# A change to a kernel

A Trainium2 kernel in raw Bass. Each change is traced through the code before it is run; then its result is given, and at the end why.

## The inputs

From the reference program:

~~~python
D_MODEL = 1024
BATCH = 1
SEQ = 512
DEPTH = 4
N_MIXERS = 3
N_MLA_LAYERS = (DEPTH + 2) // 3
N_SWA_LAYERS = (DEPTH + 1) // 3
N_FOX_LAYERS = DEPTH // 3
BLOCK = 128
NEG_INF = -1e30
RMS_EPS = 1e-6
LN_EPS = 1e-5
DEEPNORM_ALPHA = (2 * DEPTH) ** 0.25
DEEPNORM_BETA = (8 * DEPTH) ** -0.25
MLA_HEADS = 16
MLA_NOPE_DIM = 64
MLA_ROPE_DIM = 32
MLA_V_DIM = 64
MLA_Q_RANK = 384
MLA_KV_RANK = 256
ROPE_THETA = 10000.0
MLA_WIDTH = MLA_HEADS * MLA_V_DIM
MLA_IN = MLA_Q_RANK + MLA_KV_RANK + MLA_ROPE_DIM + MLA_WIDTH
SWA_Q_HEADS = 16
SWA_KV_HEADS = 4
SWA_GROUP = SWA_Q_HEADS // SWA_KV_HEADS
SWA_HEAD_DIM = 64
WINDOW = 128
SWA_WIDTH = SWA_Q_HEADS * SWA_HEAD_DIM
SWA_KV_WIDTH = SWA_KV_HEADS * SWA_HEAD_DIM
SWA_IN = 2 * SWA_WIDTH + 2 * SWA_KV_WIDTH
FOX_HEADS = 16
FOX_HEAD_DIM = 64
FOX_WIDTH = FOX_HEADS * FOX_HEAD_DIM
FOX_IN = 4 * FOX_WIDTH + FOX_HEADS
DEPTH_2 = 1
HEAD_DIM = 64
MIX_WIDTH = D_MODEL
GROUP_WIDTH = MIX_WIDTH // 4
CONV_WIDTH = 3
IDX_HEADS = 8
def setup_inputs(seed=0):
    out = dict(first_inputs(seed))
    for name, value in second_inputs(seed + 1).items():
        if name != "x":
            out[name + "_2"] = value
    return out
def setup_inputs(seed=0):
    import zlib
    import numpy as np
    out = dict(_drawn_inputs(seed))
    spreads = {}
    factors = {'mla_q_norm': 8.0, 'mla_kv_norm': 8.0, 'swa_sinks': 7.72, 'g_ple_2': 23.548}
    for name, (base, spread) in spreads.items():
        noise = np.random.default_rng([zlib.crc32(name.encode()), seed]).standard_normal(out[name].shape)
        drawn = base * np.exp(spread * noise) if base else spread * noise
        out[name] = jnp.asarray(drawn.astype(out[name].dtype))
    for name, factor in factors.items():
        out[name] = (out[name] * factor).astype(out[name].dtype)
    return out
~~~

## The kernel

This version passes the check below. Parts that the changes do not touch are left out, as marked.

~~~python
from contextlib import ExitStack
import numpy as np
import concourse.bass as bass
from concourse import mybir
F32 = mybir.dt.float32
F32R = mybir.dt.float32r
I32 = mybir.dt.int32
ALU = mybir.AluOpType
ACT = mybir.ActivationFunctionType
P = 128
S = 512
T = S // P
D = 1024
KD = D // P
# ... lines 15 to 18 left out
NEG = -1e30
BIG = 1e32
HD = 64
HEADS = 16
GROUP = 4
ROPE = 32
# ... lines 25 to 27 left out
SCALE = float(HD) ** -0.5
# ... lines 29 to 32 left out
IDX_HEADS = 8
IDX_SCALE = (IDX_HEADS ** -0.5) * (64 ** -0.5)
TAKEN = -3e38
# ... lines 36 to 38 left out
RAW = 3
LEAD = 3
UNIT = 1024
CAUSAL_KEYS = [128, 256, 384, 512]
# ... lines 43 to 48 stand in the diff
def plan_units(w):
    units = []
    def tile(name, src, c0, n=P):
        units.append((name, KD, n, [(None, 0, n, reads(src, c0, c0 + n))], 0))
    def values(src, c0):
        for half in range(2):
            units.append(("v", KD // 2, 256, [(None, 0, 256, reads(src[half * 512:(half + 1) * 512, :], c0, c0 + 256))], 0))
    def rows(name, src, n, first=0):
        for k in range(first, first + n):
            units.append((name, 1, D, [(0, 0, D, src[k * P:(k + 1) * P, :])], 0))
    def mla(j):
        w_in, wq, wkv = w["mla_w_in"][j], w["mla_w_q_up"][j], w["mla_w_kv_up"][j]
# ... lines 61 to 64 left out
            tile("gate", w_in, QR + KVR + ROPE + i * P)
# ... lines 66 to 68 left out
        def rope(g):
# ... lines 70 to 108 left out
        tile("gate", swa, D + 512 + i * P)
# ... lines 110 to 120 left out
    for i in range(-1, 7):
        if 0 <= i < 5:
            fox_pair(i + 3)
        tile("gate", fox, 3 * D + HEADS + (i + 1) * P)
        if i in FOX_VALUES:
            values(fox, 2 * D + 256 * FOX_VALUES[i])
    rows("out", w["fox_w_out"][0], KD)
    mla(1)
# ... lines 129 to 150 stand in the diff
            tile("ff_up", w["w_gate_up_2"][0], D_FF + m * P)
        rows("down", w["w_down_2"][0], hi - lo, lo)
# ... lines 153 to 155 left out
def build(nc, w, consts, out):
    units = plan_units(w)
    ctx = ExitStack()
    with ctx:
# ... lines 160 to 163 left out
        XTh, XTl = sb("XTh", [P, KD, S], F32R), sb("XTl", [P, KD, S], F32R)
        OTh, OTl = sb("OTh", [P, KD, S], F32R), sb("OTl", [P, KD, S], F32R)
        QKh, QKl = sb("QKh", [P, 8, S], F32R), sb("QKl", [P, 8, S], F32R)
        AB = sb("AB", [P, 8192])
        x_tok = AB[:, 0:T * D].rearrange("p (t n) -> p t n", t=T)
        V = sb("V", [P, T, 256])
        VV = [V, sb("V_odd", [P, T, 256])]
        G = sb("G", [P, 8, S])
        PB = AB[:, T * D:8192]
        misc = sb("misc", [P, 1152])
        w_raw = sb("w_raw", [P, RAW, UNIT])
        w_hi, w_lo = sb("w_hi", [P, RING, UNIT], F32R), sb("w_lo", [P, RING, UNIT], F32R)
        ident = sb("ident", [P, P])
        zmask = sb("zmask", [P, S])
        ones = sb("ones", [P, P])
        otmp = sb("otmp", [P, S])
        mx, nb, rs, es, ri = (sb(n, [P, 2, 8]) for n in ("mx", "nb", "rs", "es", "ri"))
# ... lines 181 to 190 left out
        iw_t = sb("iw_t", [P, T - 1, IDX_HEADS])
        top8 = sb("top8", [P, 8])
        conv_w = sb("conv_w", [P, 2, 3])
        pool_s = sb("pool_s", [P, 2])
        rel_t = sb("rel_t", [BUCKETS + 1, 8])
        scratch = nc.dram_tensor("rel_scratch", [8, 33, REL_L], F32, kind="Internal").ap()
        x_spill = nc.dram_tensor("x_spill", [T, P, D], F32, kind="Internal").ap()
        banks = ctx.enter_context(nc.psum_tensor("banks", [P, 8, S], F32))
        bank = [banks[:, i, :] for i in range(8)]
# ... lines 200 to 208 left out
        HT = PB[:, 3072:4096]
# ... lines 210 to 218 left out
        g_hi = sem("g_hi")
        g_tmp = sem("g_tmp")
# ... lines 221 to 252 left out
        idx_s, idx_r, idx_f = sem("idx_s"), sem("idx_r"), sem("idx_f")
# ... lines 254 to 258 left out
        po_lo, po_hi = sem("po_lo"), sem("po_hi")
        x_out = sem("x_out")
        x_back = [sem(f"x_back{t}") for t in range(T)]
# ... lines 262 to 283 left out
        for u, unit in enumerate(units):
# ... lines 285 to 291 left out
        def groups_stored(eng, n):
            for b in range(2):
                if (n + 1 - b) // 2:
                    eng.wait_ge(bank_free[b], (n + 1 - b) // 2)
        class Head:
            def __init__(self, q, k, rows, vb, v, keys, scale, bias, dst, gate=None, sink=None, sel=False, packed=0):
                self.q, self.k, self.rows, self.vb, self.v, self.keys, self.scale = q, k, rows, VV[vb], v, keys, scale
                self.bias, self.dst, self.gate, self.sink, self.sel, self.p0 = bias, dst, gate, sink, sel, packed
                self.window = keys is WINDOW_KEYS
                self.at = [sum(keys[:t]) for t in range(T)]
                self.pn = [256, 256, 256, 128] if self.window else [512, 384, 256, 128]
                self.pt = [0, self.pn[0], self.pn[0] + self.pn[1] + 128, self.pn[0] + self.pn[1]]
            def score(self, b, t):
                return SB[b][:, self.at[t]:self.at[t] + self.keys[t]]
# ... lines 306 to 313 stand in the diff
                self.at = [sum(keys[:t]) for t in range(T)]
                self.pn = [256, 256, 256, 128] if self.window else [512, 384, 256, 128]
# ... lines 316 to 322 left out
            def score(self, b, x, t):
                return SBP[b][x][:, self.at[t]:self.at[t] + self.keys[t]]
            def s_col(self, t):
                ts = next(ts for ts in self.s_chunks if t in ts)
# ... lines 327 to 333 left out
        def mla_pairs():
            return [Pair(3 + i % 2, i % 3, i // 2 % 2, [(i % 2 * 2 + x) * HD for x in range(2)], CAUSAL_KEYS, MLA_SCALE,
                         lambda t, x: zmask[:, S - CAUSAL_KEYS[t]:S], (OTh, OTl, MLA_OUT[i]), gate=i,
                         rope=(QKl if i % 2 else QKh)[:, 5 + i // 2 % 2, :]) for i in range(HEADS // 2)]
        def swa_pairs():
            return [Pair(4 + i % 4, i // 2, 0, [i // 2 * HD] * 2, WINDOW_KEYS, SCALE,
                         lambda t, x: misc[:, 256 + 256 * x + (128 if t == 0 else 0):512 + 256 * x],
                         (OTh, OTl, i), gate=i, sinks=(2 * i, 2 * i + 1)) for i in range(HEADS // 2)]
        def fox_pairs():
# ... lines 343 to 357 stand in the diff
        TRI = PB[:, 3584:4096]
        REL_1H, REL_V = VV[1][0:BUCKETS + 1, :, :].rearrange("p a b -> p (a b)")[:, 0:REL_L], VV[1][HD:HD + 8, :, :].rearrange("p a b -> p (a b)")[:, 0:REL_L]
# ... lines 360 to 374 left out
        def _(pe):
            c = Count()
            def three(o, ah, al, bh, bl, first, last):
                nc.tensor.matmul(o, ah, bh, start=first, stop=False, skip_group_check=True)
                nc.tensor.matmul(o, ah, bl, start=False, stop=False, skip_group_check=True)
                return nc.tensor.matmul(o, al, bh, start=False, stop=last, skip_group_check=True)
            def unit(name):
                assert units[c.u][0] == name, (name, units[c.u][0])
                pe.wait_ge(lo_done, c.u + 1)
                h, l = view(w_hi, c.u, RING), view(w_lo, c.u, RING)
                c.u += 1
                return h, l
# ... lines 387 to 393 left out
            def released():
                gone.append((grp, c.g))
# ... lines 396 to 399 left out
            def tile(name, n0=0, src=(XTh, XTl)):
# ... lines 401 to 407 left out
                        weave()
                end(mm)
# ... lines 410 to 416 stand in the diff
                    ready[c.head + h] = c.g
            def pair_values(p):
                values()
                ready_pv[c.pair + p] = c.g
            def values(head=0):
                parts = [unit("v"), unit("v")]
                for half in range(2):
                    o = begin()
                    for t in (2 * half, 2 * half + 1):
                        ts = slice(t * P, (t + 1) * P)
# ... lines 427 to 434 left out
            def attention(heads, between=None):
# ... lines 436 to 486 left out
            def pair_attention(pairs, fill, ahead):
# ... lines 488 to 543 left out
                def mix(i):
# ... lines 545 to 551 left out
                    for j in range(T):
                        for x in range(2):
                            mm = nc.tensor.matmul(o[HD * x:HD * x + HD, j * P:j * P + pr.pn[j]],
                                                  pr.vb[:, j, pr.va[x]:pr.va[x] + HD],
# ... lines 556 to 561 stand in the diff
                    elif n == 1:
                        turn(i, 0, 1)
# ... lines 564 to 604 left out
            def mid(mm):
                mm.then_inc(w_mid, 1)
# ... lines 607 to 627 stand in the diff
                        if ahead and t < 2:
                            continue
# ... lines 630 to 633 left out
                        mm = row_step(k, t, src, part, k == 0 and (first or t == T - 1), False)
                    gone.append(mid(mm))
# ... lines 636 to 642 stand in the diff
                    for i in range(held):
                        if t == 0:
# ... lines 645 to 669 left out
            def of(*tiles):
                return lambda k, ts: (tiles[0][:, k, ts], tiles[1][:, k, ts])
# ... lines 672 to 684 left out
                tile("gate")
                tile("gate")
# ... lines 687 to 753 left out
                                tile("gate")
# ... lines 755 to 759 left out
                        tile("gate")
                    elif pos == 2 and i < 6 and i % 2 == 0:
                        query(i + 3)
                def src(k, ts):
                    return OTh[:, MLA_OUT[k], ts], OTl[:, MLA_OUT[k], ts]
# ... lines 765 to 781 left out
            def pair_tile(name, p):
                tile(name)
                ready_q[c.pair + p] = c.g
            def fill(i, pos):
                if pos == 0 and i == -2:
                    pair_tile("q", 0)
                    pair_tile("q", 1)
                elif pos == 1 and -1 <= i < 5:
                    pair_tile("q", i + 3)
                elif pos == 2 and -1 <= i < 7:
                    tile("gate")
# ... lines 793 to 807 left out
            def fill(i, pos):
# ... lines 809 to 828 left out
                    tile("gate")
                elif pos == 3 and i in FOX_VALUES:
                    pair_values(2 * FOX_VALUES[i])
            pair_attention(fox_pairs(), fill, lambda k: out_ahead("out", of(OTh, OTl), k))
# ... lines 833 to 883 stand in the diff
                    tile("ff_up")
                out_rows("down", hi - lo, lambda k, ts: (ff_dst[lo + k][0][:, ff_dst[lo + k][2], ts],
                                                         ff_dst[lo + k][1][:, ff_dst[lo + k][2], ts]),
                         first=lo == 0, last=lo > 0, turned=lambda t: HT, lag=2)
# ... lines 888 to 898 left out
            for k in range(KD - 2):
                part = unit("ple_gate")
# ... lines 901 to 946 left out
        def _(act):
# ... lines 948 to 960 left out
            def advance(n=1):
                for _ in range(n):
                    if not c.early:
                        split(c.u + LEAD)
                    c.early = False
                    c.u += 1
# ... lines 967 to 971 left out
            def group():
                act.wait_ge(grp, c.g + 1)
                c.g += 1
                return bank[PROJ + (c.g - 1) % 2]
            def stored(ins):
                ins.then_inc(bank_free[(c.g - 1) % 2], 1)
            def hi(dst, src, scale=1.0):
                nc.scalar.activation(dst, src, ACT.Copy, scale=scale).then_inc(g_hi, 1)
                c.hi += 1
            def pair(slot):
                o = group()
                hi(QKh[0:HD, slot, :], o[0:HD, :])
                hi(QKh[0:HD, slot + 1, :], o[HD:P, :])
# ... lines 985 to 989 left out
            def slots_free(i):
                if i >= 0:
                    act.wait_ge(s_done, 3 * (c.head + i + 1))
            def values(half, vb=0):
                o = group()
                stored(nc.scalar.activation(VV[vb][:, 2 * half:2 * half + 2, :], o[:, :].rearrange("p (t n) -> p t n", t=2), ACT.Copy))
            def value_units(vb=0):
                advance()
                for half in range(2):
                    values(half, vb)
                advance()
# ... lines 1001 to 1004 left out
            def from_tmp(dst, src=None):
                act.wait_ge(g_tmp, c.tmp + 1)
                c.tmp += 1
                hi(dst, otmp[:, :] if src is None else src)
# ... lines 1009 to 1109 left out
            def reload(src):
                if c.spill:
                    act.wait_ge(x_out, 16 * c.spill)
                for t in range(T):
                    act.dma_start(x_tok[:, t, :], src(t)).then_inc(x_back[t], 16)
            def turned_tile(t, save=False):
                ts = slice(t * P, (t + 1) * P)
                for half in range(2):
                    act.wait_ge(xt_done, c.xt + 1)
                    c.xt += 1
                    nc.scalar.activation(XTh[:, 4 * half:4 * half + 4, ts],
                                         bank[2 * t + half][:, :].rearrange("p (k n) -> p k n", k=4), ACT.Copy)\
                        .then_inc(xt_hi, 1)
                if save:
                    spill(t)
# ... lines 1125 to 1157 left out
                c.tile += 1
                rms(src)
# ... lines 1160 to 1166 stand in the diff
                        if y:
                            y_squares(t, last_saved)
                        else:
                            ln_deviation()
                    if 0 < t <= T:
                        x_squares(t - 1)
# ... lines 1173 to 1179 stand in the diff
                for n in range(4):
                    rows = slice(ROPE * n, ROPE * n + ROPE)
                    act.dma_start(COS[rows, :], consts["rope"][0:ROPE, :]).then_inc(rope_in[j], 16)
                    act.dma_start(SIN[rows, :], consts["rope"][ROPE:2 * ROPE, :]).then_inc(rope_in[j], 16)
            def mla(j):
# ... lines 1185 to 1189 left out
                def root(n, width):
                    o = group()
                    nc.scalar.activation(DV[n], o[:, :], ACT.Sqrt, bias=eps[:, 0:1], scale=1.0 / width).then_inc(rms_dev, 1)
# ... lines 1193 to 1200 left out
                act.wait_ge(g_hi, c.hi)
                for n in range(1, 4):
                    nc.scalar.activation(QKh[ROPE * n:ROPE * n + ROPE, 7, :], QKh[0:ROPE, 7, :].bitcast(F32), ACT.Copy).then_inc(kr_done, 1)
# ... lines 1204 to 1249 left out
                pair_attention(mla_pairs(), fill)
                groups_stored(act, c.g)
# ... lines 1252 to 1258 stand in the diff
                turned_tile(t)
            for u in range(LEAD):
# ... lines 1261 to 1265 left out
            act.dma_start(misc[:, 0:256], consts["window"]).then_inc(win_in, 16)
# ... lines 1267 to 1323 left out
            def pair_tile(slot):
                advance()
                hi(QKh[:, slot, :], group()[:, :])
# ... lines 1327 to 1364 left out
            nc.scalar.activation(PB[:, 3840:4096], zmask[:, 0:256], ACT.Copy).then_inc(own, 1)
# ... lines 1366 to 1370 left out
            for h in range(8):
                for q in range(4):
# ... lines 1373 to 1421 stand in the diff
            normed_tail(KD)
            for lo, hi_m in ((0, KF_A), (KF_A, KF)):
                for m in range(lo, hi_m):
# ... lines 1425 to 1428 left out
                    h, l, ch = ff_dst[m]
                    from_tmp(h[:, ch, :])
                if lo == 0:
                    advance(hi_m)
                    act.wait_ge(w_mid, mark["y3"])
                    for half in range(2):
                        nc.scalar.activation(Y3[:, half * S:half * S + S], bank[6 + half][:, :], ACT.Copy).then_inc(y3, 1)
# ... lines 1436 to 1446 left out
        def _(dve):
            c = Count()
            def link(ins):
                ins.then_inc(chain, 1)
                c.own += 1
                dve.wait_ge(chain, c.own)
            def group():
                dve.wait_ge(grp, c.g + 1)
                c.g += 1
                return bank[PROJ + (c.g - 1) % 2]
            def stored(ins):
                ins.then_inc(bank_free[(c.g - 1) % 2], 1)
            def lo(dst, src, h):
                c.hi += 1
                dve.wait_ge(g_hi, c.hi)
                return nc.vector.tensor_tensor(dst, src, h.bitcast(F32), ALU.subtract)
            def pair(slot):
                o = group()
                lo(QKl[0:HD, slot, :], o[0:HD, :], QKh[0:HD, slot, :])
                stored(lo(QKl[0:HD, slot + 1, :], o[HD:P, :], QKh[0:HD, slot + 1, :]))
# ... lines 1467 to 1473 left out
            def slots_free(i):
                if i >= 0:
                    dve.wait_ge(s_done, 3 * (c.head + i + 1))
# ... lines 1477 to 1570 left out
            def pair_attention(pairs, fill):
                a0, n_pairs = c.pair, len(pairs)
                t_first = [c.tch + 2 * len(pairs[0].t_chunks) * i for i in range(n_pairs)]
                def maxima(i, ch):
# ... lines 1575 to 1585 left out
                    for x in range(2):
                        if ch == 0 and i >= 2:
# ... lines 1588 to 1593 stand in the diff
                    c.sch += 1
                    if ch < len(pr.s_chunks) - 1:
# ... lines 1596 to 1605 left out
                def norm(i, x):
# ... lines 1607 to 1618 left out
                def mixed(i):
# ... lines 1620 to 1622 left out
                    h, l, ch = pr.dst
                    o = group()
                    src = o[:, :]
                    if pr.gate is not None:
                        groups_stored(dve, gate_at[pr.gate])
                        if a:
                            dve.wait_ge(po_lo, a)
                        stored(nc.vector.scalar_tensor_tensor(otmp[:, :], o[:, :], 0.5, G[:, pr.gate, :], ALU.mult, ALU.mult))
# ... lines 1631 to 1644 stand in the diff
                        fill(i, 3)
                    mixed(i)
                c.tch += 2 * len(pairs[0].t_chunks) * n_pairs
                c.pair += n_pairs
            def low(t):
                ts = slice(t * P, (t + 1) * P)
                for half in range(2):
# ... lines 1652 to 1654 left out
                    nc.vector.tensor_tensor(XTl[:, ks, ts], bank[2 * t + half][:, :].rearrange("p (k n) -> p k n", k=4),
                                            XTh[:, ks, ts].bitcast(F32), ALU.subtract).then_inc(xt_lo, 1)
            def tail(make, norm=None):
                lag = 2 if norm else 1
# ... lines 1659 to 1676 left out
            def ln_tail(i):
                xt0[0] = c.xt
                def make(t):
# ... lines 1680 to 1686 left out
                    ins = nc.vector.scalar_tensor_tensor(YT, x_tok[:, t, :], ALPHA, y_of(t), ALU.mult, ALU.add)
# ... lines 1688 to 1695 left out
                    ins = nc.vector.scalar_tensor_tensor(x_tok[:, t, :], YT, r, vec[1], ALU.mult, ALU.add)
# ... lines 1697 to 1701 left out
            def rms_tail(n, last_saved=False):
                xt0[0] = c.xt
                def make(t):
                    if t == 0:
# ... lines 1706 to 1711 stand in the diff
                        dve.wait_ge(y_done, c.tile)
                        nc.vector.tensor_tensor(YT, src, Y3, ALU.add).then_inc(y_sum, 1)
                        src = YT
                    r = inverse()
                    ins = nc.vector.scalar_tensor_tensor(YT, src, r, vec[0], ALU.mult, ALU.mult)
                    link(ins)
                    nc.vector.tensor_tensor(x_tok[:, t, :], x_tok[:, t, :], YT, ALU.add).then_inc(x_new, 1)
                tail(make, lambda t: h_norm(t, vec[1]))
            def mla(j):
                def scaled(n, lo, hi):
# ... lines 1722 to 1725 left out
                    for i in range(lo, hi):
                        nc.vector.scalar_tensor_tensor(G[:, 2 + i, :], G[:, 2 + i, :], qg[:, j, i:i + 1], DV[n],
                                                       ALU.mult, ALU.mult).then_inc(c_tmp, 1)
                def low_latent(i):
                    dve.wait_ge(c_hi, 5 * j + i + 1)
                    nc.vector.tensor_tensor(OTl[:, i, :], G[:, 2 + i, :], OTh[:, i, :].bitcast(F32), ALU.subtract).then_inc(c_lo, 1)
# ... lines 1732 to 1812 left out
            def fill(i, pos):
                if pos == 0 and i == -2:
                    query_pair(0)
                    query_pair(1)
                    dve.wait_ge(x_out, 16 * T)
                elif pos == 1 and -1 <= i < 5:
                    query_pair(i + 3)
                elif pos == 2 and -1 <= i < 7:
                    gate(i + 1)
                    gate_at[i + 1] = c.g
# ... lines 1823 to 1829 left out
            for t in range(T):
                ins = nc.vector.tensor_tensor(FZ[:, HEADS * t:HEADS * t + HEADS], FZ[:, HEADS * t:HEADS * t + HEADS], bf[:, :], ALU.add)
# ... lines 1832 to 1834 left out
            def pair_tile(slot):
                o = group()
                stored(lo(QKl[:, slot, :], o[:, :], QKh[:, slot, :]))
            def fill(i, pos):
                if i == -2:
                    if pos == 0:
# ... lines 1841 to 1844 left out
                        dve.wait_ge(g_hi, c.hi)
                        for ch, sc in ((7, 1.0 / SCALE), (6, -1.0 / SCALE)):
                            ins = nc.vector.scalar_tensor_tensor(OTl[0:HEADS, ch, :], o[0:HEADS, :], sc,
# ... lines 1848 to 1851 left out
                        dve.wait_ge(x_out, 16 * T * 2)
# ... lines 1853 to 1862 left out
                    c.g += 2
            pair_attention(fox_pairs(), fill)
# ... lines 1865 to 1910 stand in the diff
                stored(lo(OTl[:, cc, :], otmp[:, :], OTh[:, cc, :]))
            for b in range(3):
# ... lines 1913 to 1919 stand in the diff
                def doubled(dst, src, by):
                    link(nc.vector.tensor_tensor(dst[:, 16:528], src[:, 16:528], src[:, 16 - by:528 - by], ALU.add))
# ... lines 1922 to 1925 left out
                    doubled(b2, b1, 8)
                for b, rows in ((b1, slice(0, HD)), (b2, slice(HD, P))):
# ... lines 1928 to 1962 stand in the diff
                    c.g += 1
                    o = group()
                    groups_stored(dve, c.g - 1)
                    h, l, ch = ff_dst[m]
                    nc.vector.tensor_tensor(otmp[:, :], o[:, :], SG[m % 2], ALU.mult).then_inc(g_tmp, 1)
# ... lines 1968 to 1973 left out
            for t in range(T):
# ... lines 1975 to 1978 left out
                for half in range(2):
                    hs = slice(half * S, half * S + S)
                    ins = nc.vector.tensor_tensor(YT[:, hs], bank[2 * t + half][:, :], G[:, 2 * t + half, :], ALU.mult)
                link(ins)
                nc.vector.tensor_tensor(x_tok[:, t, :], x_tok[:, t, :], YT, ALU.add).then_inc(fin, 1)
# ... lines 1984 to 2015 left out
    zmask = np.zeros((P, S), f)
# ... lines 2017 to 2022 left out
    rope = np.concatenate([cos, cos, -sin, sin])
# ... lines 2024 to 2050 left out
    for group, names in ((w, {n: inputs[n] for n in _INS}), (consts, tables())):
# ... lines 2052 to 2059 left out
~~~

## The check

Each version is built for the chip and then run in the instruction-level simulator with its race detector on. The run must end, and the outputs must be finite and agree with the reference within bounds. A version can fail by a data race, a semaphore race, a deadlock, NaN or inf, wrong values, a read of memory that it has not written, or a refusal by the build. The simulator fills memory that was never written with NaN and refuses most reads of bytes that still belong to an earlier tile. The race detector takes semaphore waits and drains, with what follows from them, as order. Queue order serves between TensorE's matmuls and transposes, except in the row-tile case below; on another engine it does not order a compute instruction's write after an earlier compute instruction's read, whatever the distance. It also counts as data races, when nothing orders them, two engines on one PSUM bank and 32-partition quadrant, reads included; two matmuls from different row tiles of one tiling mode into one bank and quadrant; and two Pool instructions in which different Q7 cores both read or both write the same 16 partitions, the cores being counted from each operand's start partition. A wait on an engine's compute instruction covers its earlier compute instructions. Most reads of SBUF or PSUM bytes last written under another tensor's name are refused, padding included.

## Change 1, to the kernel above

~~~diff
--- before.py
+++ after.py
@@ -43,6 +43,7 @@
 WINDOW_KEYS = [128, 256, 256, 256]
 VF_PARTS = [(0, 3), (3, 6), (6, 8)]
 FOX_VALUES = {-1: 1, 2: 2, 5: 3}
+OUT_ORDER = (0, 1, 2, 3, 6, 7, 4, 5)
 MLA_OUT = [5, 6, 7, 3, 4, 0, 1, 2]
 def reads(src, c0, c1):
     return src[:, c0:c1].rearrange("(k p) n -> p k n", p=P)
@@ -129,22 +130,28 @@
     w_in = w["w_in_2"][0]
     cq, iq, ik, iw, dq = 1024, 1792, 2304, 2368, 2376
     ikv = reads(w_in, ik, ik + HD)
-    units.append(("ik", KD, P, [(None, 0, HD, ikv), (None, HD, HD, ikv)], 0))
-    tile("iw", w_in, iw, IDX_HEADS)
+    units.append(("ik", KD, HD + IDX_HEADS, [(None, 0, HD, reads(w_in, ik, ik + HD)),
+                                             (None, HD, IDX_HEADS, reads(w_in, iw, iw + IDX_HEADS))], 0))
     for i in range(4):
         tile("iq", w_in, iq + i * P)
     for c in range(2):
         for part in range(3):
             tile("conv", w_in, 256 * part + c * P)
-    for c in range(2):
-        tile("pool", w_in, 768 + c * P)
-    for base in (dq, cq):
-        for i in range(2):
-            tile("q", w_in, base + i * P)
-            tile("k", w_in, base + 256 + i * P)
-            if i == 0:
-                values(w_in, base + 512)
-    rows("out", w["w_out_2"][0], KD)
+    def rel_q(p):
+        tile("q", w_in, (dq, cq)[p // 2] + p % 2 * P)
+    def rel_k(p):
+        tile("k", w_in, (dq, cq)[p // 2] + 256 + p % 2 * P)
+    tile("pool", w_in, 768)
+    rel_q(0)
+    rel_k(0)
+    tile("pool", w_in, 768 + P)
+    values(w_in, dq + 512)
+    for p in range(1, 4):
+        rel_q(p)
+        rel_k(p)
+    values(w_in, cq + 512)
+    for k in OUT_ORDER:
+        units.append(("out", 1, D, [(0, 0, D, w["w_out_2"][0][k * P:(k + 1) * P, :])], 0))
     for lo, hi in ((0, KF_A), (KF_A, KF)):
         for m in range(lo, hi):
             tile("ff_gate", w["w_gate_up_2"][0], m * P)
@@ -306,8 +313,8 @@
             def tiles(self, j):
                 return range(j, min(j + 2, T) if self.window else T)
         class Pair:
-            def __init__(self, q, k, vb, va, keys, scale, bias, dst, gate=None, sinks=None, rope=None, aug=None):
-                self.rope, self.aug = rope, aug
+            def __init__(self, q, k, vb, va, keys, scale, bias, dst, gate=None, sinks=None, rope=None, aug=None, sel=False):
+                self.rope, self.aug, self.sel = rope, aug, sel
                 self.q, self.k, self.vb, self.va, self.keys, self.scale = q, k, VV[vb], va, keys, scale
                 self.bias, self.dst, self.gate, self.sinks = bias, dst, gate, sinks
                 self.window = keys is WINDOW_KEYS
@@ -343,15 +350,16 @@
             return [Pair(i % 3, 3 + i % 3, i // 2 % 2, [(i % 2 * 2 + x) * HD for x in range(2)], CAUSAL_KEYS, SCALE,
                          lambda t, x: zmask[:, S - CAUSAL_KEYS[t]:S], (OTh, OTl, i), gate=i,
                          aug=(QKl if i // 2 % 2 else QKh, ROPE * (i % 2), i // 2)) for i in range(HEADS // 2)]
-        def rel_heads():
-            return [Head(i % 4, 4 + i % 4, HD, i // 4, i % 4 * HD, CAUSAL_KEYS, SCALE,
-                         lambda t, h=(i + 4) % 8: G[:, h, S - CAUSAL_KEYS[t]:S],
-                         (OTh, OTl, (6, 4)[i // 4] + i % 4 // 2, HD * (i % 2)), sel=i >= 4) for i in range(8)]
+        def rel_pairs():
+            return [Pair(p, 4 + p, 1 - p // 2, [(p % 2 * 2 + x) * HD for x in range(2)], CAUSAL_KEYS, SCALE,
+                         lambda t, x, p=p: G[:, (2 * p + x + 4) % 8, S - CAUSAL_KEYS[t]:S],
+                         (OTh, OTl, (6, 7, 4, 5)[p]), sel=p >= 2) for p in range(4)]
         SEL = [None, misc[:, 0:256], misc[:, 256:640], misc[:, 640:1152]]
         WORK = SEL
-        RELU = [PB[:, 896:1408], PB[:, 1408:1920]]
-        CONV_A, CONV_H, CONV_Y = PB[:, 1920:2432], PB[:, 2446:2960], PB[:, 2976:3488]
-        POOL_B = [PB[:, 1920:2448], PB[:, 2448:2976], PB[:, 2976:3504]]
+        RELU = [PB[:, S * i:S * i + S] for i in range(4)]
+        IW = PB[HD:HD + IDX_HEADS, 0:S]
+        CONV_A, CONV_H, CONV_Y = PB[:, 2048:2560], PB[:, 2574:3088], PB[:, 3104:3616]
+        POOL_B = [PB[:, 2048:2576], PB[:, 2576:3104], PB[:, 3104:3632]]
         POOL_W = [PB[:, 3840 + P * c:3840 + P * (c + 1)] for c in range(2)]
         FZ, FA, FE = (AB[:, 5120 + T * HEADS * i:5120 + T * HEADS * (i + 1)] for i in range(3))
         FT = AB[:, 5312:5312 + T * HEADS].rearrange("p (t h) -> p t h", t=T)
@@ -410,7 +418,7 @@
                 weave()
                 released()
             ready, ready_v = {}, {}
-            ready_q, ready_pv, ready_rope = {}, {}, {}
+            ready_q, ready_pv, ready_rope, mixed_at = {}, {}, {}, {}
             def head_tile(name, *heads):
                 tile(name)
                 for h in heads:
@@ -556,6 +564,7 @@
                                                   PTP[x][:, pr.pt[j]:pr.pt[j] + pr.pn[j]], start=(j == 0), stop=(j == T - 1),
                                                   skip_group_check=True)
                     end(mm)
+                    mixed_at[a] = c.g
                 def step(i, n):
                     if n == 0:
                         turn(i, 0, 0)
@@ -607,21 +616,26 @@
                 c.sq += 1
                 return (w_mid, c.sq)
             begun = []
-            def out_ahead(name, src, k):
+            def out_ahead(name, src, k, chunk_at=None):
                 pe.wait_ge(ps_free, c.sch)
-                pe.wait_ge(po_lo, c.pair + k + 1)
+                if chunk_at:
+                    groups_stored(pe, chunk_at(k))
+                else:
+                    pe.wait_ge(po_lo, c.pair + k + 1)
                 begun.append(unit(name))
                 for t in range(2):
                     row_step(k, t, src, begun[k], k == 0, False)
                     weave()
-            def out_rows(name, n, src, first=True, last=True, turned=None, lag=1):
+            def out_rows(name, n, src, first=True, last=True, turned=None, lag=1, chunk_at=None):
                 paired = bool(begun)
                 if not begun:
                     groups_stored(pe, c.g)
                 held = RING if last else 0
                 for k in range(n - held):
                     ahead = k < len(begun)
-                    if paired:
+                    if chunk_at:
+                        groups_stored(pe, chunk_at(k))
+                    elif paired:
                         pe.wait_ge(po_lo, c.pair - KD + k + 1)
                     part = begun[k] if ahead else unit(name)
                     for t in range(T):
@@ -636,7 +650,9 @@
                 if not last:
                     return
                 begun.clear()
-                if paired:
+                if chunk_at:
+                    groups_stored(pe, chunk_at(n - 1))
+                elif paired:
                     pe.wait_ge(po_lo, c.pair)
                 parts = []
                 for t in range(T):
@@ -833,51 +849,63 @@
             out_rows("out", KD, of(OTh, OTl), turned=lambda t: x_tok[:, t, :])
             mla(1)
             tile("ik")
-            h, l = unit("iw")
+            at_ik = c.g
+            tile("iq", n0=P)
+            tile("iq", n0=P)
             o = begin()
+            groups_stored(pe, at_ik)
             for t in range(1, T):
-                for k in range(KD):
-                    ts = slice(t * P, (t + 1) * P)
-                    mm = three(o[:, IDX_HEADS * (t - 1):IDX_HEADS * t], XTh[:, k, ts], XTl[:, k, ts],
-                               h[:, k, :], l[:, k, :], k == 0, k == KD - 1)
+                mm = nc.tensor.transpose(o[:, IDX_HEADS * (t - 1):IDX_HEADS * t], IW[:, t * P:(t + 1) * P],
+                                         ident[HD:HD + IDX_HEADS, HD:HD + IDX_HEADS])
             end(mm)
-            released()
-            for i in range(4):
-                tile("iq", n0=P)
-            groups_stored(pe, c.g)
-            for t in range(1, T):
-                for h in range(IDX_HEADS):
-                    n = c.idx
-                    if n >= 2:
-                        pe.wait_ge(idx_r, n - 1)
-                    r = slice(HD * (h % 2), HD * (h % 2) + HD)
-                    qs = slice((t - 1) * P, t * P)
-                    keys = CAUSAL_KEYS[t]
-                    three(bank[n % 2][:, 0:keys], QKh[r, h // 2, qs], QKl[r, h // 2, qs],
-                          QKh[r, 4, 0:keys], QKl[r, 4, 0:keys], True, True).then_inc(idx_s, 1)
-                    c.idx += 1
-            for cc in range(2):
-                for part in range(3):
-                    tile("conv")
-            for cc in range(2):
-                tile("pool")
+            tile("iq", n0=P)
+            tile("iq", n0=P)
+            def idx_block(n):
+                t, h0 = 1 + n // 2, n % 2 * 4
+                keys = CAUSAL_KEYS[t]
+                qs = slice((t - 1) * P, t * P)
+                if n == 0:
+                    groups_stored(pe, c.g)
+                else:
+                    pe.wait_ge(idx_r, 4 * n)
+                for half in range(2):
+                    for p, (qp, kp) in enumerate(((QKh, QKh), (QKh, QKl), (QKl, QKh))):
+                        for x in range(2):
+                            r = slice(HD * x, HD * x + HD)
+                            mm = nc.tensor.matmul(bank[2 * half + x][:, 0:keys], qp[r, h0 // 2 + half, qs], kp[r, 4, 0:keys],
+                                                  start=p == 0, stop=p == 2, skip_group_check=True)
+                    mm.then_inc(idx_s, 1)
+            def pooled(cc):
                 o = begin()
                 pe.wait_ge(pool_d, cc + 1)
                 if cc == 0:
                     pe.wait_ge(pool_in, 80)
                 end(nc.tensor.matmul(o[:, :], POOL_W[cc], POOL_B[0][:, 16:528], start=True, stop=True))
-            def between(i):
-                if i < GROUP:
-                    h, step = i + GROUP, i % GROUP
-                    if step % 2 == 0:
-                        head_tile("q", h, h + 1)
-                        head_tile("k", h, h + 1)
-                    elif step == 1:
-                        values(h - 1)
-            for i in range(GROUP):
-                between(i - GROUP)
-            attention(rel_heads(), between)
-            out_rows("out", KD, of(OTh, OTl), turned=lambda t: HT, lag=2)
+            for n in range(6):
+                idx_block(n)
+                tile("conv")
+            tile("pool")
+            pair_tile("q", 0)
+            pooled(0)
+            pair_tile("k", 0)
+            tile("pool")
+            pair_values(0)
+            pooled(1)
+            at_mixed = c.g
+            def fill(i, pos):
+                if pos == 1:
+                    if i < 1:
+                        pair_tile("q", i + 3)
+                        pair_tile("k", i + 3)
+                    elif i == 1:
+                        pair_values(2)
+            def src(k, ts):
+                return OTh[:, OUT_ORDER[k], ts], OTl[:, OUT_ORDER[k], ts]
+            def chunk_at(k):
+                return at_mixed if k < 4 else mixed_at[c.pair - 8 + k]
+            pe.wait_ge(idx_r, 24)
+            pair_attention(rel_pairs(), fill, lambda k: out_ahead("out", src, k, chunk_at))
+            out_rows("out", KD, src, turned=lambda t: HT, lag=2, chunk_at=chunk_at)
             for lo, hi in ((0, KF_A), (KF_A, KF)):
                 for m in range(lo, hi):
                     tile("ff_gate")
@@ -1160,7 +1188,7 @@
             def ln_deviation():
                 c.ln += 1
                 deviation([(0, 1, mv[:, 1:2], 1.0, 1)], (ln_var, c.ln))
-            def normed_tail(n, y=True, last_saved=False):
+            def normed_tail(n, y=True, last_saved=False, save=False):
                 advance(n - LEAD)
                 for t in range(T + 2):
                     if t < T:
@@ -1173,7 +1201,7 @@
                     if t == T + 1:
                         advance(LEAD)
                     if t >= 2:
-                        turned_tile(t - 2)
+                        turned_tile(t - 2, save)
                 if not y:
                     c.tile += T
             def rope_tables(j):
@@ -1252,7 +1280,7 @@
                 reload((lambda t: x_spill[t]) if j else (lambda t: w["x"][0, t * P:(t + 1) * P, :]))
                 vectors(3 * j, w["ln_g"][3 * j], w["ln_b"][3 * j], *([w["g_mix_pre_2"][0]] if j else []))
                 if j:
-                    normed_tail(KD, y=False)
+                    normed_tail(KD, y=False, save=True)
                 else:
                     layer_tail(save=True)
             for t in range(T):
@@ -1373,49 +1401,63 @@
                     src = scratch[h].rearrange("q l -> (q l)")[P - 1 - 32 * q:P - 1 - 32 * q + 32 * (REL_L - 1)]
                     act.dma_start(G[32 * q:32 * q + 32, h, :], src.rearrange("(q l) -> q l", l=REL_L - 1)[:, 0:S]).then_inc(rel_in, 16)
             advance()
-            hi(QKh[:, 4, :], group()[:, :])
-            advance()
-            stored(nc.scalar.activation(iw_t[:, :, :], group()[:, 0:3 * IDX_HEADS].rearrange("p (t h) -> p t h", t=3), ACT.Copy))
-            for i in range(4):
+            o = group()
+            nc.scalar.activation(IW, o[HD:HD + IDX_HEADS, :], ACT.Copy)
+            for x in range(2):
+                hi(QKh[HD * x:HD * x + HD, 4, :], o[0:HD, :])
+            def index_query(i):
                 advance()
                 hi(QKh[:, i, 0:S - P], group()[:, 0:S - P])
-            for t in range(1, T):
-                for h in range(IDX_HEADS):
-                    n = c.idx
-                    act.wait_ge(idx_s, n + 1)
-                    if n >= 2:
-                        act.wait_ge(idx_f, n - 1)
-                    keys = CAUSAL_KEYS[t]
-                    nc.scalar.activation(RELU[n % 2][:, 0:keys], bank[n % 2][:, 0:keys], ACT.Relu).then_inc(idx_r, 1)
-                    c.idx += 1
-            for cc in range(2):
+            index_query(0)
+            index_query(1)
+            stored(nc.scalar.activation(iw_t[:, :, :], group()[:, 0:3 * IDX_HEADS].rearrange("p (t h) -> p t h", t=3), ACT.Copy))
+            index_query(2)
+            index_query(3)
+            def idx_block(n):
+                keys = CAUSAL_KEYS[1 + n // 2]
+                for h in range(4):
+                    m = 4 * n + h
+                    if h % 2 == 0:
+                        act.wait_ge(idx_s, m // 2 + 1)
+                    if n:
+                        act.wait_ge(idx_f, m - 3)
+                    nc.scalar.activation(RELU[h][:, 0:keys], bank[h][:, 0:keys], ACT.Relu).then_inc(idx_r, 1)
+            def pair_tile(slot):
                 advance()
-                stored(nc.scalar.activation(CONV_A, group()[:, :], ACT.Copy))
-                advance()
-                c.g += 1
-                advance()
-                c.g += 1
-                from_tmp(OTh[:, cc, :])
-            for cc in range(2):
+                hi(QKh[:, slot, :], group()[:, :])
+            def pool_tile(cc):
                 advance()
                 o = group()
                 act.wait_ge(pool_r, 1 + cc)
                 stored(nc.scalar.activation(POOL_B[0][:, 16:528], o[:, :], ACT.Copy))
-                c.g += 1
-                from_tmp(OTh[:, 2 + cc, :])
-            def between(i):
-                if i < GROUP:
-                    h, step = i + GROUP, i % GROUP
-                    if step % 2 == 0:
-                        slots_free(i + 1)
-                        for slot in (step, 4 + step):
-                            advance()
-                            pair(slot)
-                    elif step == 1:
-                        value_units(h // GROUP % 2)
-            for i in range(GROUP):
-                between(i - GROUP)
-            attention(rel_heads(), between)
+            for n in range(6):
+                idx_block(n)
+                advance()
+                if n % 3 == 0:
+                    stored(nc.scalar.activation(CONV_A, group()[:, :], ACT.Copy))
+                else:
+                    c.g += 1
+                if n % 3 == 2:
+                    from_tmp(OTh[:, n // 3, :])
+            pool_tile(0)
+            pair_tile(0)
+            c.g += 1
+            from_tmp(OTh[:, 2, :])
+            pair_tile(4)
+            pool_tile(1)
+            value_units(1)
+            c.g += 1
+            from_tmp(OTh[:, 3, :])
+            def fill(i, pos):
+                if pos == 1:
+                    if i < 1:
+                        pair_tile(i + 3)
+                        pair_tile(i + 7)
+                    elif i == 1:
+                        value_units(0)
+            pair_attention(rel_pairs(), fill)
+            groups_stored(act, c.g)
+            reload(lambda t: x_spill[t])
             vectors(4, w["g_mix_post_2"][0], w["g_ffn_pre_2"][0])
             act.dma_start(misc[:, 0:D].rearrange("p (t n) -> p t n", t=T),
                           w["p_2"][0, 0].rearrange("(t p) n -> p t n", p=P)).then_inc(p_in, 16)
@@ -1588,6 +1630,11 @@
                             dve.wait_ge(pt_done, t_first[i - 2] + (x + 1) * len(pr.t_chunks))
                         for t in pr.s_chunks[ch]:
                             o = bank[2 * (c.sch % 2) + x][:, pr.s_col(t):pr.s_col(t) + pr.keys[t]]
+                            if pr.sel and t:
+                                link(nc.vector.tensor_tensor(pr.score(b, x, t), o, pr.bias(t, x), ALU.add))
+                                ins = nc.vector.tensor_tensor_reduce(pr.score(b, x, t), pr.score(b, x, t), SEL[t], 1.0, -3e38,
+                                                                     ALU.add, ALU.max, mx[:, b, 4 * x + t:4 * x + t + 1])
+                                continue
                             ins = nc.vector.tensor_tensor_reduce(pr.score(b, x, t), o, pr.bias(t, x), 1.0, -3e38,
                                                                  ALU.add, ALU.max, mx[:, b, 4 * x + t:4 * x + t + 1])
                     ins.then_inc(ps_free, 1)
@@ -1631,14 +1678,24 @@
                         src = otmp[:, :]
                     fill(i, 3)
                     dve.wait_ge(po_hi, a + 1)
-                    nc.vector.tensor_tensor(l[:, ch, :], src, h[:, ch, :].bitcast(F32), ALU.subtract).then_inc(po_lo, 1)
+                    ins = nc.vector.tensor_tensor(l[:, ch, :], src, h[:, ch, :].bitcast(F32), ALU.subtract)
+                    if pr.gate is None:
+                        stored(ins)
+                    else:
+                        ins.then_inc(po_lo, 1)
                 for i in range(-2, n_pairs):
+                    late = i + 2 < n_pairs and pairs[i + 2].sel and not pairs[i + 1].sel
+                    if late:
+                        norm(i + 1, 0)
+                        norm(i + 1, 1)
                     fill(i, 0)
                     maxima(i + 2, 0)
                     maxima(i + 2, 1)
-                    norm(i + 1, 0)
+                    if not late:
+                        norm(i + 1, 0)
                     fill(i, 1)
-                    norm(i + 1, 1)
+                    if not late:
+                        norm(i + 1, 1)
                     fill(i, 2)
                     maxima(i + 2, 2)
                     if i < 0:
@@ -1706,6 +1763,8 @@
                         dve.wait_ge(vec_in[n], 32)
                     else:
                         dve.wait_ge(x_new, T * (n - 3) + t)
+                    if n == 4:
+                        dve.wait_ge(x_back[t], 16 * 5)
                     src = y_of(t)
                     c.tile += 1
                     if last_saved and t == T - 1:
@@ -1865,46 +1924,54 @@
             ln_tail(2)
             mla(1)
             o = group()
-            stored(lo(QKl[:, 4, :], o[:, :], QKh[:, 4, :]))
-            c.g += 1
+            lo(QKl[0:HD, 4, :], o[0:HD, :], QKh[0:HD, 4, :])
+            stored(lo(QKl[HD:P, 4, :], o[0:HD, :], QKh[HD:P, 4, :]))
             for i in range(4):
                 o = group()
                 stored(lo(QKl[:, i, 0:S - P], o[:, 0:S - P], QKh[:, i, 0:S - P]))
+                if i == 1:
+                    c.g += 1
             groups_stored(dve, c.g)
-            for t in range(1, T):
-                for h in range(IDX_HEADS):
-                    n = c.idx
-                    dve.wait_ge(idx_r, n + 1)
-                    r = RELU[n % 2][:, 0:CAUSAL_KEYS[t]]
-                    if h == 0:
-                        ins = nc.vector.tensor_scalar(WORK[t], r, iw_t[:, t - 1, h:h + 1], None, ALU.mult)
+            def idx_block(n):
+                t, h0 = 1 + n // 2, n % 2 * 4
+                for h in range(4):
+                    dve.wait_ge(idx_r, 4 * n + h + 1)
+                    r = RELU[h][:, 0:CAUSAL_KEYS[t]]
+                    weight = iw_t[:, t - 1, h0 + h:h0 + h + 1]
+                    if h0 + h == 0:
+                        ins = nc.vector.tensor_scalar(WORK[t], r, weight, None, ALU.mult)
                     else:
-                        dve.wait_ge(idx_f, n)
-                        ins = nc.vector.scalar_tensor_tensor(WORK[t], r, iw_t[:, t - 1, h:h + 1], WORK[t], ALU.mult, ALU.add)
+                        dve.wait_ge(idx_f, 4 * n + h)
+                        ins = nc.vector.scalar_tensor_tensor(WORK[t], r, weight, WORK[t], ALU.mult, ALU.add)
                     ins.then_inc(idx_f, 1)
-                    c.idx += 1
-                dve.wait_ge(idx_f, c.idx)
-                link(nc.vector.scalar_tensor_tensor(WORK[t], WORK[t], IDX_SCALE, zmask[:, S - CAUSAL_KEYS[t]:S],
-                                                    ALU.mult, ALU.add))
+                if h0:
+                    dve.wait_ge(idx_f, 4 * n + 4)
+                    link(nc.vector.scalar_tensor_tensor(WORK[t], WORK[t], IDX_SCALE, zmask[:, S - CAUSAL_KEYS[t]:S],
+                                                        ALU.mult, ALU.add))
             rounds = [t for t in range(1, T) for _ in range(TOPK // 8)]
             def top(n):
                 for _ in range(min(n, len(rounds))):
                     t = rounds.pop(0)
                     link(nc.vector.max(top8[:, :], WORK[t]))
                     link(nc.vector.match_replace(WORK[t], top8[:, :], WORK[t], TAKEN))
-            nc.vector.memset(PB[:, 2446:2448], 0.0)
+            nc.vector.memset(CONV_H[:, 0:2], 0.0)
             for cc in range(2):
+                idx_block(3 * cc)
                 c.g += 1
-                top(3)
+                if cc:
+                    top(2)
+                idx_block(3 * cc + 1)
+                top(2)
                 o = group()
                 groups_stored(dve, c.g - 1)
                 stored(nc.vector.tensor_tensor(CONV_H[:, 2:514], o[:, :], CONV_A, ALU.mult))
                 groups_stored(dve, c.g)
-                top(3)
                 link(nc.vector.tensor_scalar(CONV_Y, CONV_H[:, 0:512], conv_w[:, cc, 0:1], None, ALU.mult))
                 for tap in (1, 2):
                     link(nc.vector.scalar_tensor_tensor(CONV_Y, CONV_H[:, tap:tap + 512], conv_w[:, cc, tap:tap + 1], CONV_Y,
                                                         ALU.mult, ALU.add))
+                idx_block(3 * cc + 2)
+                top(1)
                 o = group()
                 groups_stored(dve, c.g - 1)
                 nc.vector.tensor_tensor(otmp[:, :], o[:, :], CONV_Y, ALU.mult).then_inc(g_tmp, 1)
@@ -1913,7 +1980,7 @@
                 ins = nc.vector.memset(POOL_B[b][:, 0:16], 0.0)
             ins.then_inc(pool_r, 1)
             dve.wait_ge(pool_in, 80)
-            for cc in range(2):
+            def pool_tile(cc):
                 c.g += 1
                 groups_stored(dve, c.g)
                 v0, b1, b2 = POOL_B
@@ -1928,35 +1995,44 @@
                     link(nc.vector.tensor_tensor(b[rows, 16:528], b[rows, 16:528], V2[rows, cc, :], ALU.mult))
                     ins = nc.vector.tensor_tensor(v0[rows, 16:528], b[rows, 16:528], v0[rows, 16:528], ALU.subtract)
                 ins.then_inc(pool_d, 1)
+            def pooled(cc):
                 o = group()
                 groups_stored(dve, c.g - 1)
-                if cc:
-                    nc.vector.tensor_scalar(otmp[:, :], o[:, :], pool_s[:, cc:cc + 1], None, ALU.mult).then_inc(g_tmp, 1)
-                else:
-                    nc.vector.tensor_scalar(otmp[:, :], o[:, :], pool_s[:, cc:cc + 1], None, ALU.mult).then_inc(g_tmp, 1)
+                nc.vector.tensor_scalar(otmp[:, :], o[:, :], pool_s[:, cc:cc + 1], None, ALU.mult).then_inc(g_tmp, 1)
+                if cc == 0:
                     nc.vector.memset(POOL_B[0][:, 0:16], 0.0).then_inc(pool_r, 1)
                 stored(lo(OTl[:, 2 + cc, :], otmp[:, :], OTh[:, 2 + cc, :]))
-                top(5)
+            def pair_tile(slot):
+                o = group()
+                stored(lo(QKl[:, slot, :], o[:, :], QKh[:, slot, :]))
+            top(3)
+            pool_tile(0)
+            pair_tile(0)
+            pooled(0)
+            top(3)
+            pair_tile(4)
+            top(3)
+            pool_tile(1)
+            top(2)
+            c.g += 2
+            pooled(1)
             dve.wait_ge(rel_in, 16 * 32)
-            def between(i):
-                if i < GROUP:
-                    step = i % GROUP
-                    if step % 2 == 0:
-                        slots_free(i + 1)
-                        for slot in (step, 4 + step):
-                            pair(slot)
-                            top(3)
-                    elif step == 1:
+            dve.wait_ge(x_out, 16 * T * 4)
+            def fill(i, pos):
+                if pos == 0 and i == 0:
+                    top(48)
+                    link(nc.vector.tensor_scalar(misc[:, :], misc[:, :], TAKEN / 2, NEG, ALU.is_gt, ALU.mult))
+                elif pos == 1:
+                    if i < 1:
+                        top(4)
+                        pair_tile(i + 3)
+                        top(4)
+                        pair_tile(i + 7)
+                    elif i == 1:
                         c.g += 2
-                        top(4)
-                    if i == GROUP - 2:
-                        top(48)
-                        link(nc.vector.tensor_scalar(misc[:, :], misc[:, :], TAKEN / 2, NEG, ALU.is_gt, ALU.mult))
-                    elif i >= 0:
-                        top(3)
-            for i in range(GROUP):
-                between(i - GROUP)
-            attention(rel_heads(), between)
+                elif pos == 2 and i < 0:
+                    top(2)
+            pair_attention(rel_pairs(), fill)
             rms_tail(4)
             for lo_m, hi_m in ((0, KF_A), (KF_A, KF)):
                 for m in range(lo_m, hi_m):
~~~

### Trace

1. Hunks in order.
- `OUT_ORDER = (0,1,2,3,6,7,4,5)` added.
- `plan_units`: "ik" and "iw" merge into one unit of 72 columns; pool, q, k and v units are reordered; "out" rows follow `OUT_ORDER`.
- `Pair` gains `sel`.
- `rel_pairs` replaces `rel_heads`; `RELU` becomes four slices PB[0:2048]; new `IW` on PB partitions 64..71, columns 0:512; `CONV_*` and `POOL_B` move up by 128.
- PE: `mixed_at`; `chunk_at` waits in `out_ahead` and `out_rows`; transposes of `IW`; `idx_block` on banks 0..3; rel attention through `pair_attention`.
- ACT: `normed_tail(save=True)` adds a spill; `IW` copy; two `hi` into `QKh[:, 4]`; `idx_block`; reload from `x_spill`.
- DVE: `sel` branch in `maxima`; `stored` for ungated pairs; `late` order; `x_back` wait; two `lo`; `idx_block`; `top` schedule.

2. Do the unit names line up? Plan: ik, iq×4, conv×6, pool, q0, k0, pool, v, v, q1, k1, q2, k2, q3, k3, v, v, out×8. PE: ik, iq×4, conv×6, pool, q, k, pool, `pair_values(0)`, then `fill` at pos 1 for i = -2, -1, 0 gives q,k for p = 1, 2, 3, and i = 1 gives values. The sequences agree. ACT advances 1+4+6+1+1+1+1+2+6+2 = 25 times, against 25 units before "out".

3. Do the group counts agree? PE: ik, iq, iq, transposes, iq, iq = 6. ACT: ik, query 0, query 1, `iw_t`, query 2, query 3 = 6. DVE: ik, i=0, i=1, `c.g += 1`, i=2, i=3 = 6. After conv, PE makes pool, q, pooled, k, pool, values×2, pooled = 8. ACT and DVE each step through 8 in the same order. Each group has one `stored`.

4. Is `IW` written before the transpose reads it? ACT: `nc.scalar.activation(IW, o[HD:HD + IDX_HEADS, :], ACT.Copy)` has no increment. The next two `hi` increment `g_hi`. DVE `lo` waits on `g_hi` and its second `lo` is `stored`. PE calls `groups_stored(pe, at_ik)`. A wait on the later ACT instruction covers the earlier copy, so the chain holds. `RELU[0]` overlays `IW`; ACT writes it after `idx_s >= 1`, incremented by matmuls queued behind the transposes. Source and destination both start at partition 64. The output width of `tile` comes from lines 401 to 407, which are left out.

5. Is `stored(lo(QKl[HD:P, 4, :], o[0:HD, :], QKh[HD:P, 4, :]))` legal? The PSUM input starts at partition 0 and the SBUF input at 64. The Trainium skill, "VectorE: DVE Perf Modes", states that the refusal and the hang concern two SBUF inputs; this instruction has one. A bank conflict is another question. With c.hi = H, the first `lo` waits `g_hi >= H+1` and reads `o[0:HD, :]`. ACT's second `hi` reads the same `o[0:HD, :]` and increments to H+2. Nothing makes the first `lo` wait for H+2, and ACT waits on nothing from DVE between its two `hi`. Both engines read one bank, quadrants 0 and 1, unordered. The check counts this, reads included, and the Trainium skill, "PSUM — Partial Sum Buffer", lists read against read as a collision. In `pair(slot)` the second `hi` reads `o[HD:P]`, other quadrants than the first `lo`; the old ik code had a single `hi`. This overlap is new: a data race.

6. PE `idx_block`: do row tiles share a bank? x = 0 uses rows 0..63 into bank `2*half`, x = 1 rows 64..127 into `2*half+1`. Every block keeps that mapping, so each bank sees one row tile. Each bank opens with `start=p == 0`. Head `h0 + 2*half + x` lands in bank h, matching the weight `h0 + h`. For n = 1 PE waits `idx_r >= 4`, all four Relu of block 0; for n = 5, 20. `idx_s` rises twice a block: ACT waits 1, 2 for n = 0 and 11, 12 for n = 5.

7. `RELU[h]` reuse: ACT at m waits `idx_f >= m-3`, the completion of DVE read m-4 of the same slice (m = 4: 1; m = 23: 20). DVE waits `idx_r >= m+1`. Is there a cycle with conv? PE block n+1 needs ACT block n, which needs DVE block n-1. DVE runs block n before conv group n. ACT `from_tmp` at n = 2 needs DVE conv group 2, after DVE block 2, after ACT block 2, already issued. The waits form a chain with no loop.

8. `top` order: `rounds` holds t = 1 first. cc = 0 calls `top(2)` after block 1, which finishes `WORK[1]`, then `top(1)`; cc = 1 adds 2+2+1, total 8. `TOPK` is left out; if it gives at least 8 rounds per tile these all fall on t = 1, and `WORK[2]`, `WORK[3]` are finished by block 5. `top(48)` drains the rest before the mask, at i = 0 pos 0, ahead of `maxima(2, 0)`, the first `sel` pair.

9. `POOL_B[0]` = PB[2048:2576] covers `CONV_A` and two columns of the gap; `POOL_B[1][:, 0:16]` covers `CONV_H` columns 2..17. The memsets follow the `stored(lo(...))` whose `g_hi` wait follows `g_tmp`, which follows the linked conv reads. `POOL_B[2]` ends at 3632, below `POOL_W` at 3840.

10. Spill counts: printed waits are `16*T`, `16*T*2`, and new `16*T*4`. A third spill is plausible from the FoX tail, with the new one fourth; the `save` sites of swa and FoX are left out. `x_back[t] >= 80` means a fifth reload: mla 0, swa, fox, mla 1, new. The lines for swa and fox are left out, so the count is not confirmed.

11. `chunk_at(k)`: inside `pair_attention` c.pair is not yet advanced, and only k < 4 is safe there. In `out_rows` c.pair = a0+4, so k = 4..7 gives a0..a0+3, keys that `mixed_at[a]` set, and chunks 6, 7, 4, 5 match `OUT_ORDER`. How many k `ahead` receives is in left-out lines; a k of 4 or more there would index older pairs, which also exist as keys. The ACT side of `mixed` for `gate is None` is left out too.

12. `sel` branch: `link` orders the add before the reduce on the same score slice. `late` is true at i = 0 only, moving both `norm(1, x)` ahead of `top(48)`. QK slots 0..7 are each written once, slot 0 after the pool group, which follows block 5 on PE.

13. Weighing. The unordered reads of the ik bank by ACT's second `hi` and DVE's first `lo` follow from printed lines and hold on every schedule, and they come at the start of the changed section. The counts in steps 10 and 11 are unconfirmed, and a too-high count would hang only later. The printed lines give no ground for a build refusal. The forecast is a data race on the PSUM bank of the ik group.

Verdict before the run: it fails with a data race (chance of passing: 6 in 100).

### Result

The version failed with a data race.

~~~text
PsumBankConflict: PSUM bank conflict (core 0): DVE READ(banks) and the earlier Activation READ(banks) both use PSUM bank 7, partitions 0-31, and nothing orders them: the earlier instruction is Activation instruction #1027 and engine DVE is only synchronized with Activation instructions through #1026.
Prior Instruction I-12514 : ACT Activation out=[dt.float32r@QKh_set+264192:[[4096, 64], [1, 512]]] in=[dt.float32@banks_set+3584:[[4096, 64], [1, 512]], 0, 1, 0] func=ActivationFunctionType.Copy  update:S[g_hi]++1
Current Instruction I-15326 : DVE TensorTensor wait:S[g_hi]>=117 out=[dt.float32r@QKl_set+2048:[[4096, 64], [1, 512]]] in=[dt.float32@banks_set+3584:[[4096, 64], [1, 512]], dt.float32@QKh_set+2048:[[4096, 64], [1, 512]]] op=AluOpType.subtract 
~~~

## Trying a fix

Step 5 found it. DVE's first `lo` waits `g_hi` >= 117, Activation #1026; #1027, writing `QKh[HD:P, 4, :]`, raises 118 and reads the same bank 7 quadrants. DVE needs 118 before either subtraction; `c.hi + 2` supplies it while both copies stay.

~~~diff
--- before.py
+++ after.py
@@ -1925,4 +1925,5 @@
             mla(1)
             o = group()
+            dve.wait_ge(g_hi, c.hi + 2)
             lo(QKl[0:HD, 4, :], o[0:HD, :], QKh[0:HD, 4, :])
             stored(lo(QKl[HD:P, 4, :], o[0:HD, :], QKh[HD:P, 4, :]))
~~~

The wait orders both ACT reads, and the earlier `IW` copy, before DVE touches the bank. ACT raises both counts without waiting on DVE in between, so no cycle arises, and `c.hi` still advances once per `lo`. No space or group count changes. The remaining risk is a second fault hidden so far: the spill and reload counts, or the ungated pair path and `ahead` handling in left-out lines. The printed parts look consistent, so a pass is likelier. Chance of passing: 77 in 100.

The patched version passed the check.

The run confirms that this wait removes the reported conflict, and that the simulator finds no later fault in the changed section; the patched version was not run on a chip. The patch cures the fault. It gives up only the overlap of DVE's first subtraction with ACT's second copy, which was the conflict itself. No hunk of the change was tested alone.

## Why change 1 failed

The rule comes from the check: two engines on one PSUM bank and quadrant need an order, reads included. The Trainium skill, "PSUM — Partial Sum Buffer", agrees, and reports that overlapping ScalarE and VectorE reads raise a collision error and mostly return wrong data, so on a chip the two reads could return wrong data when they overlap (not run). Before the change, one `hi(QKh[:, 4, :], ...)` was ACT's only read of the bank, and the wait inside `lo` covered it.

The trace in hindsight. Step 5 decided it, naming the pair and the missing wait.

Step 9 is false in "two columns of the gap": `CONV_A` ends at 2560 and `CONV_H` starts at 2574, so `POOL_B[0]`, ending at 2576, covers all 14 gap columns plus `CONV_H[:, 0:2]`. Step 11 is right that older pairs exist as keys: k = 4 inside `pair_attention` would read `mixed_at[a0 - 4]`, an earlier group, so the wait would be too weak and no missing key would reveal it. Step 12's "each written once" holds for the pair tiles alone: the index queries and the ik copies wrote slots 0 to 4 before them.

Steps 4, 8, 10 and 11 rested in part on left-out lines. The patched version differs by one wait and passes, so in the simulator the counts `16 * T * 4` and `16 * 5`, the `top` order and the `ahead` range are good enough for the check.

To carry over. When two engines access one PSUM bank and 32-partition quadrant, check that every such pair of accesses is ordered, in one direction or the other, reads included. A wait for the copy whose output an instruction consumes covers that copy and the earlier ones on its engine, but not a later access by that engine to the same bank and quadrant.
